# A change to a kernel

A Trainium2 kernel in raw Bass. Each change is traced through the code before it is run; then its result is given, and at the end why.

## The inputs

From the reference program:

~~~python
D_MODEL = 1024
BATCH = 1
SEQ = 1024
DEPTH = 1
DEC_BATCH = 8
DEC_SEQ = 4
PAST_LEN = 4096
PAGE_SIZE = 128
N_META = 16
MIX_WIDTH = D_MODEL
GLA_HEADS = 4
GLA_DV = MIX_WIDTH // 2 // GLA_HEADS
GLA_DK = GLA_DV // 2
GLA_GATE_RANK = 16
GLA_TAU = 16.0
GLA_CHUNK = 64
MLA_HEADS = 8
MLA_DV = MIX_WIDTH // 2 // MLA_HEADS
MLA_NOPE = 64
MLA_ROPE = 32
MLA_Q_LORA = 384
MLA_KV_LORA = 256
MLA_SCALE = (MLA_NOPE + MLA_ROPE) ** -0.5
ROPE_BASE = 10000.0
Q_BLOCK = 128
D_FF = 2816
CONV_W = 3
DN_ALPHA = (2.0 * DEPTH) ** 0.25
DN_BETA = (8.0 * DEPTH) ** -0.25
NORM_EPS = 1e-5
NEG_INF = -1e30
IN_SIZES = (GLA_HEADS * GLA_DK, GLA_HEADS * GLA_DK, GLA_HEADS * GLA_DV, GLA_HEADS * GLA_DV,
            GLA_GATE_RANK, MLA_Q_LORA, MLA_KV_LORA, MLA_ROPE)
IN_OFFSETS = tuple(int(o) for o in np.cumsum(IN_SIZES)[:-1])
IN_COLS = int(sum(IN_SIZES))
V_START = 2 * GLA_HEADS * GLA_DK
V_END = V_START + GLA_HEADS * GLA_DV
kernel_name = 'hymba_gla_mla_deepnorm_step'
~~~

The reference program's inputs, by name, type and shape:

~~~text
x_prompt: float32 [1, 1024, 1024]
x_sample: float32 [8, 4, 1024]
cache_ckv: float32 [320, 128, 256]
cache_krope: float32 [320, 128, 32]
page_table: int32 [8, 32]
state_gla: float32 [8, 4, 64, 128]
state_conv: float32 [8, 2, 2816]
meta_tokens: float32 [16, 1024]
ln_emb_g: float32 [1024]
ln_emb_b: float32 [1024]
w_in: float32 [1024, 2224]
w_gate_up: float32 [16, 256]
b_gate: float32 [256]
gla_norm_g: float32 [128]
mla_q_norm_g: float32 [384]
mla_kv_norm_g: float32 [256]
w_uq: float32 [384, 768]
w_uk: float32 [256, 512]
w_uv: float32 [256, 512]
w_o: float32 [1024, 1024]
ln1_g: float32 [1024]
ln1_b: float32 [1024]
w_ffn_in: float32 [1024, 5632]
conv_w: float32 [3, 2816]
conv_b: float32 [2816]
w_down: float32 [2816, 1024]
ln2_g: float32 [1024]
ln2_b: float32 [1024]
~~~

## The kernel

This version passes the check below. Parts that the changes do not touch are left out, as marked.

~~~python
from contextlib import ExitStack
import numpy as np
import concourse.bass as bass
from concourse import mybir
ALU = mybir.AluOpType
ACT = mybir.ActivationFunctionType
AX = mybir.AxisListType
F32 = mybir.dt.float32
F32R = mybir.dt.float32r
I32 = mybir.dt.int32
P = 128
D = 1024
KC = D // P
SEQ = 1024
N_META = 16
DEC_B, DEC_T = 8, 4
NS = DEC_B * DEC_T
T = NS + N_META + SEQ
ROWS0 = NS + N_META
NT = 1 + SEQ // P
# ... lines 21 to 26 left out
MH, NOPE, ROPE, VD = 8, 64, 32, 64
QD = NOPE + ROPE
QL, KVL = 384, 256
MLA_SCALE = QD ** -0.5
DFF = 2816
# ... lines 32 to 43 left out
C_ID, C_COS, C_SIN, C_CM, C_SN, C_SEG = 0, 128, 272, 416, 544, 608
# ... lines 45 to 47 left out
def shape_constants():
# ... lines 49 to 51 left out
    half = ROPE // 2
# ... lines 53 to 77 left out
    w[:, SEQ:] = np.tile(c[0:32, C_CM:C_CM + 32], (4, 1))
    lane = (np.arange(P) % 8).astype(np.float32).reshape(P, 1)
    return c, g, s, w, lane
def build(nc, ins, outs):
    with ExitStack() as ctx:
        base = 16512
        limit = 229344 - base
        def at(name, shape, off, dt=F32):
            n = int(np.prod(shape[1:])) * 4
            assert off + n <= limit, (name, off, n, limit)
            return nc.alloc_sbuf_tensor_at(name, list(shape), dt, offset=base + off)
        def sem(name):
            return ctx.enter_context(nc.semaphore(name))
        ps = ctx.enter_context(nc.psum_tensor("ps", [P, 8, 512], F32))
# ... lines 92 to 101 left out
        E0 = 14688
# ... lines 103 to 156 left out
        def dve_settle(ins):
            steps["dve"] += 1
            ins.then_inc(dve_step, 1)
            nc.vector.wait_ge(dve_step, steps["dve"])
        def pool_settle(ins):
            steps["pool"] += 1
            ins.then_inc(pool_step, 1)
            nc.gpsimd.wait_ge(pool_step, steps["pool"])
        def act_settle(ins):
            steps["act"] += 1
            ins.then_inc(act_step, 1)
# ... lines 168 to 188 left out
        def load_x(sp, n):
# ... lines 190 to 193 left out
            if i == 0:
                sp.dma_start(xs[n % XS][0:NS, :], ins["x_sample"].rearrange("b t d -> (b t) d")).then_inc(x_loaded[n % XS], 16)
                sp.dma_start(xs[n % XS][NS:ROWS0, :], ins["meta_tokens"]).then_inc(x_loaded[n % XS], 16)
            else:
                sp.dma_start(xs[n % XS][:, :], ins["x_prompt"][0, P * (i - 1):P * i, :]).then_inc(x_loaded[n % XS], 16)
        def x_count(n):
            return 16 * (n // XS + 1) + (16 if AB_TILES[n] == 0 else 0)
        def load_w(sp, s):
# ... lines 202 to 204 left out
            sp.dma_start(w_raw[W_SLOT[s]][:, :, 0:n],
                         ins["w_in"][:, c:c + n].rearrange("(k p) n -> p k n", p=P)).then_inc(w_loaded[W_SLOT[s]], 16)
# ... lines 207 to 215 left out
        def sp_ab(sp):
            load_x(sp, 0)
            for t, name in ((lng, "ln_emb_g"), (lnb, "ln_emb_b")):
                sp.dma_start(t[:, :], ins[name].rearrange("(a d) -> a d", a=1).broadcast_to((P, D))).then_inc(gain_loaded, 16)
# ... lines 220 to 224 left out
            sp.dma_start(consts[:, P:C_N], ins["c_f32"][:, P:C_N]).then_inc(const_loaded, 16)
            sp.dma_start(gmask[:, :], ins["c_mask"]).then_inc(const_loaded, 16)
            sp.dma_start(kvg[:, :], ins["mla_kv_norm_g"].rearrange("(a d) -> a d", a=1).broadcast_to((P, KVL))).then_inc(const_loaded, 16)
# ... lines 228 to 231 left out
            sp.dma_start(lane[:, :], ins["c_lane"]).then_inc(const_loaded, 16)
            sp.dma_start(ptab[:, :], ins["page_table"].rearrange("b (w q) -> (b w) q", q=16)).then_inc(const_loaded, 16)
# ... lines 234 to 241 left out
            sp.dma_start(wgu[:, :], ins["w_gate_up"]).then_inc(gla_loaded, 16)
            sp.dma_start(scanm[:, :], ins["c_scan"]).then_inc(gla_loaded, 16)
# ... lines 244 to 455 left out
        def act_ab(act):
            act.dma_start(ident, ins["c_f32"][:, 0:P]).then_inc(ident_loaded, 16)
# ... lines 458 to 558 left out
        t_x = at("t_x", [P, 2, T], O_DECAY)
        t_b = at("t_b", [P, 2, T], O_DECAY + 8576)
        t_a = at("t_a", [P, 2, T], O_GATE)
        t_e = at("t_e", [P, 2, T], O_GATE + 8576)
        lane = at("lane", [P, 1], O_DECAY)
        ptab = at("ptab", [2 * DEC_B, 16], O_DECAY + 64, I32)
        pagef = at("pagef", [2 * DEC_B, 16, 8], O_DECAY + 128)
        row_at = at("row_at", [P, 2 * DEC_B, 4], 3520, I32)
        rope_at = at("rope_at", [P, 2 * DEC_B], 3776, I32)
        first_row = at("first_row", [P, 2 * DEC_B], 3840)
        scanm = at("scanm", [P, T], O_GATE + 8576)
        aT = at("aT", [RANK, T], O_GATE + 12864)
        wgu = at("wgu", [RANK, 256], 5440)
# ... lines 572 to 578 stand in the diff
        qbz = at("qbz", [P, 2, DEC_B, ROWS0], E0 + 14912)
        ogb = [at(f"ogb{i}", [P, 2, 2, GV], o) for i, o in enumerate((E0 + 17984, E0 + 47168))]
        sq_junk = at("sq_junk", [P, GV], E0 + 49216)
# ... lines 582 to 612 left out
        mult, add, sub = ALU.mult, ALU.add, ALU.subtract
        U_BANKS = ((2, 3, 7), (4, 5, 6))
        RUNS = ((0, NS, DEC_T), (NS, ROWS0, N_META), (ROWS0, T, CH))
# ... lines 616 to 618 left out
        def sp_c(sp):
            sp.wait_ge(group_done, last_group[7] + 1)
            for m in range(2):
                sp.dma_start(s_in[:, m, :, :], ins["state_gla"][:, 2 * m:2 * m + 2, :, :]
# ... lines 623 to 772 left out
        def dve_c(dve):
# ... lines 774 to 795 left out
            def states(i):
                for c in range(2):
# ... lines 798 to 801 left out
                    for m in range(2):
                        last = nc.vector.scalar_tensor_tensor(
                            out=sst[(n + 1) % 4][:, m, :], in0=sst[n % 4][:, m, :], scalar=ebl[:, m, 9 + n:10 + n],
                            in1=ps[:, 2 + c, P * m:P * m + P], op0=mult, op1=add)
# ... lines 806 to 829 left out
            for m in range(2):
                dve.wait_ge(u_done, m + 1)
                for b in range(DEC_B):
                    nc.vector.scalar_tensor_tensor(
                        out=s_in[:, m, b, :], in0=s_in[:, m, b, :], scalar=ebl[:, m, b:b + 1],
                        in1=ps[:, U_BANKS[m][b // 4], GV * (b % 4):GV * (b % 4) + GV], op0=mult, op1=add)
# ... lines 836 to 846 left out
        def pool_c(pool):
            for i in range(NT):
                r = rows(i)
                pool.wait_ge(osum_ready, i + 1)
                pool_settle(nc.gpsimd.tensor_scalar(orow[0:r, i % 2, 4:8], orow[0:r, i % 2, 0:4], 1.0 / GV, EPS, mult, add))
# ... lines 852 to 858 left out
            pool.wait_ge(state_ready, 2 + 16)
            pool.dma_start(outs["gla_prompt"][0].rearrange("(m h) d e -> (h d) m e", m=2),
# ... lines 861 to 869 stand in the diff
        v_h = at("v_h", [P, SEQ // P, 512], E0 + 139200)
        v_tail = at("v_tail", [N_META, 512], E0 + 155584)
        w_uk = at("w_uk_sb", [P, 2, 512], E0 + 25600)
        w_uv_p = at("w_uv_p", [P, 2, 512], E0 + 29696)
        w_ukT = at("w_ukT", [NOPE, MH, 2, P], E0 + 161728)
# ... lines 875 to 881 stand in the diff
        mla_loaded = sem("mla_loaded")
        prep_done = sem("prep_done")
# ... lines 884 to 889 left out
        waiting = [("v", j) for j in range(SEQ // P)] + [("vt", 0)]
        blocks = [("kn", hp, b) for b in range(3) for hp in range(4)]
        reach = {("v", j): tile_of(NS + P * (j + 1)) for j in range(SEQ // P)}
# ... lines 893 to 914 left out
        def out_of_psum(eng, key):
            eng.wait_ge(prep_act, act_at[index[key] + 1])
            if dve_at[index[key] + 1]:
                eng.wait_ge(prep_dve, dve_at[index[key] + 1])
        def sp_d(sp):
            sp.wait_ge(group_done, len(groups))
            sp.dma_start(w_uk[:, :, :], ins["w_uk"].rearrange("(k p) n -> p k n", p=P)).then_inc(mla_loaded, 16)
            sp.wait_ge(u_done, 2)
            sp.dma_start(w_uv_p[:, :, :], ins["w_uv"].rearrange("(k p) n -> p k n", p=P)).then_inc(mla_loaded, 16)
            sp.wait_ge(state_ready, 2)
            sp.wait_ge(state_stored, 32)
            sp.dma_start(w_uq[:, :, :, :], ins["w_uq"].rearrange("(k p) (h d) -> p k h d", p=P, d=QD)).then_inc(mla_loaded, 16)
# ... lines 927 to 1111 left out
        def wait_group_out(eng, g):
            eng.wait_ge(pt_act, group_out_at[g][0])
            if group_out_at[g][1]:
                eng.wait_ge(pt_dve, group_out_at[g][1])
# ... lines 1116 to 1347 left out
        def slot_free(eng, z):
            if z == 0:
                eng.wait_ge(prep_done, index[("ckv", NT - 1)] + 1)
                eng.wait_ge(latent_stored, 96)
            if z == 1:
                eng.wait_ge(score_done, N_ATT)
            if z >= SLOTS:
                eng.wait_ge(spv_done, z - SLOTS + 1 + (z - SLOTS) // 8 + 1)
# ... lines 1356 to 1373 left out
        def sp_e(sp):
            sp.wait_ge(prep_done, index[("qn", 3, 2)] + 1)
            sp.dma_start(wide[:, :], ins["c_wide"]).then_inc(mla_loaded, 16)
# ... lines 1377 to 1379 left out
            sp.dma_start(w_uv[:, :, :], ins["w_uv"].rearrange("(k p) n -> p k n", p=P)).then_inc(mla_loaded, 16)
# ... lines 1381 to 1400 left out
        def wait_turn_out(eng, n):
            z, t = divmod(n, N_TURN)
            if turn_engine(n) == "act":
                eng.wait_ge(past_act, 4 * z + t // 2 + 1)
            else:
                eng.wait_ge(past_dve, 5 * z + t // 2 + 1)
# ... lines 1407 to 1496 left out
        def take_out(eng, copy, t, z, n):
            eng.wait_ge(past_turned, n + 1)
            if z >= 2:
                eng.wait_ge(ss_done, z - 2 + (z - 2) // 8 + 2)
# ... lines 1501 to 1559 left out
        def wo_low_part(dve, n):
            k = W_ORDER[n]
            dve.wait_ge(wo_high, n + 1)
            nc.vector.tensor_tensor(wo_lo[:, k, :], wo_raw[:, k, :], wo_hi(k).bitcast(F32), sub).then_inc(wo_split, 1)
# ... lines 1564 to 1572 left out
        def dve_e(dve):
            dve.wait_ge(o_out, N_JOBS)
            dve.wait_ge(latent_stored, 96)
            def maxes(k):
# ... lines 1577 to 1581 left out
                if s is None:
                    dve_settle(nc.vector.tensor_tensor(x, x, consts[:, C_SN + NS * g:C_SN + NS * g + NS], add))
# ... lines 1584 to 1596 left out
            def accumulate(k):
# ... lines 1598 to 1603 left out
                else:
                    last = nc.vector.scalar_tensor_tensor(out=l, in0=sst_m[:, k - 1, M_L:M_L + 1], scalar=a,
                                                          in1=sst_m[:, k, M_SUM:M_SUM + 1], op0=mult, op1=add)
# ... lines 1607 to 1611 left out
                else:
                    last = nc.vector.scalar_tensor_tensor(out=o, in0=o, scalar=a, in1=ps[:, 7, 0:KVL], op0=mult, op1=add)
# ... lines 1614 to 1620 left out
            for k in range(n + 1):
# ... lines 1622 to 1630 left out
                if k >= 1:
                    accumulate(k - 1)
                if k < n and s_steps[k][1] is not None and z + 1 < SETS:
# ... lines 1634 to 1644 stand in the diff
        wo_read = sem("wo_read")
        cat_high = sem("cat_high")
        cat_split = sem("cat_split")
        mix_done = sem("mix_done")
        h1_ready = sem("h1_ready")
        h1_stored = [sem(f"h1_stored{i}") for i in range(2)]
# ... lines 1651 to 1656 stand in the diff
        HALF = (T - FIRST_UP) // 2
        SUB = ((0, 266), (266, 264))
        N_META_UP = 4
# ... lines 1660 to 1663 left out
        def frows(i):
            return rows(F_TILES[i])
        def up_spans(i):
            if F_TILES[i]:
                return ((fcol(i), 0, P),)
            return ((FIRST_UP, 0, NS), (FIRST_UP + NS, FIRST_UP + NS, ROWS0))
        def sp_f(sp):
# ... lines 1671 to 1673 left out
            for t, name in ((lng, "ln1_g"), (lnb, "ln1_b")):
                sp.dma_start(t[:, :], ins[name].rearrange("(a d) -> a d", a=1).broadcast_to((P, D))).then_inc(gain_loaded, 16)
            for i in range(XS):
                sp.wait_ge(h_stored[i], 16 * (3 if i == 0 else 2))
            for i in range(NT):
                if i == 1:
                    sp.wait_ge(so_turned, 3)
                if i >= 2:
                    sp.wait_ge(h1_stored[i % 2], 16 * (i // 2))
                    sp.wait_ge(h1_turned, 2 * (i - 1))
                r = frows(i)
                sp.dma_start(hr[i % 2][0:r, :], h_res[fcol(i):fcol(i) + r, :]).then_inc(hr_loaded[i % 2], 16)
        def cat_hi(act, i):
            if i == 1:
                act.wait_ge(spv_done, N_S)
            if i >= 2:
                act.wait_ge(mix_done, 2 * (i - 1))
# ... lines 1691 to 1701 stand in the diff
                for h in range(2):
                    act.wait_ge(h1_turned, 2 * i + h + 1)
                    for c, a, b in up_spans(i):
# ... lines 1705 to 1710 stand in the diff
            for i in range(NT - 2):
                cat_hi(act, i + 2)
                h1_hi(i)
# ... lines 1714 to 1719 left out
        def dve_f(dve):
            for j in range(4, KC):
                wo_low_part(dve, j)
            def h1_lo(i):
                for h in range(2):
                    dve.wait_ge(h1_high, 2 * i + h + 1)
                    for c, a, b in up_spans(i):
                        last = nc.vector.tensor_tensor(h1T_lo[:, 4 * h:4 * h + 4, c:c + b - a],
                                                       ps[:, 4 + h, :].rearrange("p (k t) -> p k t", k=4)[:, :, a:b],
                                                       h1T_hi[:, 4 * h:4 * h + 4, c:c + b - a].bitcast(F32), sub)
                    last.then_inc(h1_split, 1)
            def tile_sum(i):
                r = frows(i)
                x = hr[i % 2][0:r, :]
                dve.wait_ge(mix_done, 2 * (i + 1))
                dve.wait_ge(hr_loaded[i % 2], 16 * (i // 2 + 1))
                b = mix_bank(i)
                dve_settle(nc.vector.scalar_tensor_tensor(out=x, in0=x, scalar=ALPHA,
                                                          in1=ps[0:r, b:b + 2, :].rearrange("p b c -> p (b c)"),
                                                          op0=mult, op1=add))
                norm_stats(i, r, x).then_inc(stats_done, 1)
            def tile_norm(i):
                r = frows(i)
                dve.wait_ge(rstd_done, NT + i + 1)
                norm_apply(i, r, hr[i % 2][0:r, :]).then_inc(h1_ready, 1)
            cat_lo(dve, 1)
            dve.wait_ge(gain_loaded, 64)
            for i in range(NT - 1):
                tile_sum(i)
                if i + 2 < NT:
                    cat_lo(dve, i + 2)
# ... lines 1751 to 1762 stand in the diff
                k = W_ORDER[n]
                c = slice(512 * h, 512 * h + 512)
                return mm3(ps[:, mix_bank(i) + h, :], [x[i % 2][:, k, :] for x in (cs_hi, cs_lo)],
                           [wo_hi(k)[:, c], wo_lo[:, k, c]], n == 0, n == KC - 1)
            def first_mix():
                pe.wait_ge(cat_split, 1)
                for n in range(KC):
                    pe.wait_ge(wo_split, n + 1)
                    for h in range(2):
                        last = mix_part(0, n, h)
                        if n == KC - 1:
                            last.then_inc(mix_done, 1)
            def mix(i):
                pe.wait_ge(cat_split, i + 1)
                if i >= 2:
                    pe.wait_ge(stats_done, NT + i - 1)
                for h in range(2):
                    for n in range(KC):
                        last = mix_part(i, n, h)
                    last.then_inc(mix_done, 1)
                    if i == 1 and h == 0:
                        decode_values(pe)
            def turn(i):
                r = frows(i)
                pe.wait_ge(h1_ready, i + 1)
# ... lines 1788 to 1793 stand in the diff
                    last.then_inc(h1_turned, 1)
            def last_mix():
                i = NT - 1
                pe.wait_ge(cat_split, NT)
                for n in range(KC):
                    for h in range(2):
                        last = mix_part(i, n, h)
                        if n == KC - 1:
                            last.then_inc(mix_done, 1)
# ... lines 1803 to 1813 left out
            pe.wait_ge(h1_split, 2 * (NT - 1))
# ... lines 1815 to 1817 left out
        def pool_f(pool):
            for i in range(NT):
                r = frows(i)
                x = hr[i % 2][0:r, :]
# ... lines 1822 to 1824 left out
                pool.dma_start(h1_res[fcol(i):fcol(i) + r, :], x).then_inc(h1_stored[i % 2], 16)
# ... lines 1826 to 1828 left out
        a11, a21 = f_raw[0][:, :, 0, :], f_raw[0][:, :, 1, :]
        a12, a22 = f_raw[1][:, :, 0, :], f_raw[1][:, :, 1, :]
# ... lines 1831 to 1846 stand in the diff
        gap_lo = at("gap_lo", [P, 4, T], E0 + 162240)
        GAP = slice(FIRST_UP + HALF, T)
# ... lines 1849 to 1854 stand in the diff
        old_out = sem("old_out")
# ... lines 1856 to 1863 stand in the diff
        op_high = sem("op_high")
        op_split = sem("op_split")
# ... lines 1866 to 1870 left out
        ext_old = sem("ext_old")
        g_done = sem("g_done")
# ... lines 1873 to 1879 stand in the diff
        S_OF = (0, 2, 2, 3, 0, 4, 0)
        def product_count(c, q):
# ... lines 1882 to 1891 left out
        def quarter(x, j, n):
            c = FIRST_UP + HALF * n
            return x[:, 4 * j:4 * j + 4, c:c + HALF]
# ... lines 1895 to 1901 stand in the diff
        def load_unit(sp, c, h):
            w = ins["w_ffn_in"].rearrange("(k p) (u f) -> p k u f", p=P, u=2)
            for u in range(2):
                sp.dma_start(f_raw[h][:, :, u, :], w[:, 4 * h:4 * h + 4, u, bass.ds(c * P, P)]).then_inc(f_loaded[h], 16)
        def store_gated(sp, c):
# ... lines 1907 to 1917 stand in the diff
            with sp.Fori(1, FC - 1) as c:
                sp.wait_ge(s_done, 4 * c)
# ... lines 1920 to 1924 left out
            sp.wait_ge(h1_turned, 2 * NT)
# ... lines 1926 to 1928 left out
        def up_part(pe, u, b, h):
# ... lines 1930 to 1932 left out
            for k in range(4):
                last = mm3(ps[:, 3 * u + b, 0:n], [x[h][:, k, u, :] for x in (f_hi, f_lo)],
                           [x[:, 4 * h + k, c0:c0 + n] for x in (h1T_hi, h1T_lo)],
                           h == 0 and k == 0, h == 1 and k == 3)
            return last
        def pe_g(pe):
            for j in range(6):
                if j == 0:
                    pe.wait_ge(old_loaded, 16)
                    pe.wait_ge(stats_done, 2 * NT)
                for c in range(4 * j, min(4 * j + 4, FC)):
                    last = nc.tensor.transpose(ps[:, 6 + j // 3, 64 * (j % 3) + 16 * (c % 4):64 * (j % 3) + 16 * (c % 4) + 16],
                                               old_rows[:, P * c:P * c + P], ident[0:16, 0:16])
            last.then_inc(old_turned, 1)
            def product(c, q):
                pe.wait_ge(op_split, split_count(c, q))
                if T_READY[q]:
                    pe.wait_ge(t_split, T_READY[q])
# ... lines 1951 to 1960 left out
                for s, (c0, n) in enumerate(SUB):
                    for k in range(4):
                        (ah, al), (bh, bl) = (op_hi[q][:, k, :], op_lo[q][:, k, :]), b_part(q, h1T_hi, h1T_lo, k, c0, n)
# ... lines 1964 to 1969 left out
            pe.wait_ge(h1_split, 2 * NT)
# ... lines 1971 to 1980 left out
        def high(act, c, h):
            act.wait_ge(f_loaded[h], 32 * c + 32)
            nc.scalar.activation(f_hi[h][:, :, :, :], f_raw[h][:, :, :, :], ACT.Copy).then_inc(op_high, 1)
        def op_high_part(act, c, q):
            if q in (0, 4, 6):
                act.wait_ge(f_loaded[0 if q == 0 else 1], 32 * c + 32)
            else:
                act.wait_ge(s_done, 4 * c - 4 + S_OF[q])
            nc.scalar.activation(op_hi[q][:, :, :], OP_OF[q], ACT.Copy).then_inc(op_high, 1)
# ... lines 1990 to 1999 left out
        def act_g(act):
            act.wait_ge(old_turned, 1)
            flat = oldT[:, :, :, :].rearrange("p c b j -> p (c b j)")
            nc.scalar.activation(flat[:, 0:192], ps[:, 6, 0:192], ACT.Copy)
# ... lines 2004 to 2014 stand in the diff
            act.wait_ge(a_mm, 1)
            nc.scalar.activation(ext[:, 0:EXT].rearrange("p (b j) -> p b j", b=DEC_B)[:, :, 2:],
                                 ps[:, 0, 0:NS].rearrange("p (b t) -> p b t", b=DEC_B), ACT.Copy)
# ... lines 2018 to 2029 stand in the diff
                act.wait_ge(prod_done, product_count(c - 1, 6))
                op_high_part(act, c, 6)
# ... lines 2032 to 2036 left out
                if more:
                    op_high_part(act, c + 1, 0)
                silu(act, c - 1)
                if more:
                    for q in range(1, 4):
                        act.wait_ge(prod_done, product_count(c, q))
                        op_high_part(act, c + 1, q)
# ... lines 2044 to 2048 left out
                nc.scalar.activation(ext[:, 0:EXT].rearrange("p (b j) -> p b j", b=DEC_B)[:, :, 2:],
                                     ps[:, 0, 0:NS].rearrange("p (b t) -> p b t", b=DEC_B), ACT.Copy)
                nc.scalar.activation(ext[:, EXT:EXT + 232], ps[:, 0, 34:266], ACT.Copy)
                nc.scalar.activation(ext[:, EXT + 232:EXT + 496], ps[:, 1, 0:264], ACT.Copy).then_inc(x_out, 1)
                if more:
                    op_high_part(act, c + 1, 4)
                    act.wait_ge(prod_done, product_count(c, 5))
                    op_high_part(act, c + 1, 5)
# ... lines 2057 to 2063 left out
        def low(dve, c, h):
            dve.wait_ge(op_high, 2 * c + (h + 1))
            nc.vector.tensor_tensor(f_lo[h][:, :, :, :], f_raw[h][:, :, :, :], f_hi[h][:, :, :, :].bitcast(F32),
                                    sub).then_inc(op_split, 1)
# ... lines 2068 to 2077 stand in the diff
            else:
                dve.wait_ge(conv_dve, 2 * c + 1)
            nc.vector.scalar_tensor_tensor(out=conv[:, :], in0=ext[:, j:j + LC],
                                           scalar=vcol[:, bass.ds(c + V_ROWS["conv_w"] + j * FC, 1)],
                                           in1=conv[:, :], op0=mult, op1=add).then_inc(conv_dve, 1)
        def gated_up(dve, c):
# ... lines 2084 to 2087 left out
            n = (NS + SEQ) // 2
            nc.vector.tensor_tensor(gst[:, 0, 0:NS].rearrange("p (b t) -> p b t", b=DEC_B),
                                    conv[:, 0:EXT].rearrange("p (b j) -> p b j", b=DEC_B)[:, :, 0:DEC_T],
                                    up[:, 0, 0:NS].rearrange("p (b t) -> p b t", b=DEC_B), mult)
            m = HALF - NS - N_META_UP
# ... lines 2093 to 2139 stand in the diff
                op_low_part(dve, c, 6)
                if more:
                    op_low_part(dve, c + 1, 0)
# ... lines 2143 to 2145 left out
                for s, (c0, n) in enumerate(SUB):
                    last = nc.vector.tensor_tensor(u2[:, c0:c0 + n], ps[:, 2 + s, 0:n], p1[:, c0:c0 + n], add)
                last.then_inc(acc_out, 1)
                if more:
                    sums(dve, c + 1)
                gated_up(dve, c - 1)
                dve.wait_ge(prod_done, product_count(c, 3))
                for s, (c0, n) in enumerate(SUB):
                    last = nc.vector.tensor_tensor(u3[:, c0:c0 + n], ps[:, 2 + s, 0:n], p1[:, c0:c0 + n], add)
                last.then_inc(acc_out, 1)
                dve.wait_ge(acc_out, acc_count(c, U3))
                for s, (c0, n) in enumerate(SUB):
                    last = nc.vector.tensor_tensor(up[:, 1, c0:c0 + n], ps[:, 4 + s, 0:n], u3[:, c0:c0 + n], add)
                last.then_inc(acc_out, 1)
                if more:
                    for q in range(1, 5):
                        op_low_part(dve, c + 1, q)
# ... lines 2163 to 2167 left out
                for s, (c0, n) in enumerate(SUB):
                    e = EXT + 496 + c0
                    last = nc.vector.tensor_tensor(ext[:, e:e + n], ps[:, 4 + s, 0:n], u2[:, c0:c0 + n], add)
                last.then_inc(acc_out, 1)
                if more:
                    op_low_part(dve, c + 1, 5)
# ... lines 2174 to 2176 left out
                for s, (c0, n) in enumerate(SUB):
                    last = nc.vector.tensor_tensor(up[:, 0, c0:c0 + n], ps[:, 2 + s, 0:n], p1[:, c0:c0 + n], add)
                last.then_inc(acc_out, 1)
            with dve.Fori(1, FC - 1) as c:
                body(c, True)
            body(FC - 1, False)
            late_tap(dve, FC - 1, 1)
# ... lines 2184 to 2209 stand in the diff
                pool.wait_ge(x_out, ext_count(c))
                if not (isinstance(c, int) and c == 0):
                    pool.wait_ge(acc_out, acc_count(c, C12))
                nc.gpsimd.tensor_copy(newT[:, bass.ds(c, 1), 0:16].rearrange("p a (b j) -> p (a b) j", b=DEC_B), e[:, :, 4:6])
                nc.gpsimd.tensor_copy(newT[:, bass.ds(c, 1), 16:18].rearrange("p a j -> p (a j)"),
                                      ext[:, EXT + SEQ:EXT + SEQ + 2]).then_inc(new_kept, 1)
# ... lines 2216 to 2228 left out
        d_raw = [at(f"d_raw{i}", [P, D], o) for i, o in enumerate((6400, 10496, E0 + 8192, E0 + 12288))]
        d_hi = [at(f"d_hi{i}", [P, D], o, F32R) for i, o in enumerate((E0, E0 + 113312, E0 + 24576))]
        d_lo = [at(f"d_lo{i}", [P, D], o, F32R) for i, o in enumerate((E0 + 4096, E0 + 117408, E0 + 28672))]
# ... lines 2232 to 2235 left out
        yd = at("yd", [NS, D], E0 + 36864)
        y = [at(f"y{i}", [P, D], E0 + 152512 + 4096 * i) for i in range(6)]
        new_rows = at("new_rows", [18, DFF], E0 + 177088)
        ln2g = at("ln2g", [P, D], E0 + 188352)
        ln2b = at("ln2b", [P, D], E0 + 192448)
# ... lines 2241 to 2260 left out
        def load_d(sp, m):
            g, k = h_steps[m]
            c, n = step_cols(g)
            sp.dma_start(d_raw[m % RAW][:, :], ins["w_down"][P * k:P * k + P, :]).then_inc(d_loaded[m % RAW], 16)
# ... lines 2265 to 2275 left out
        def step_low(dve, m):
# ... lines 2277 to 2280 left out
            nc.vector.tensor_tensor(d_lo[m % SPL][:, :], d_raw[m % RAW][:, :], d_hi[m % SPL][:, :].bitcast(F32),
                                    sub).then_inc(d_split, 1)
        Y_LOAD_AT = {(0, 4): 0, (0, 6): 1, (0, 8): 2, (1, 4): 3, (1, 6): 4, (1, 8): 5, (1, 12): 6, (2, 4): 7, (2, 6): 8}
        def sp_h(sp):
# ... lines 2285 to 2288 left out
            for i in range(2):
                sp.wait_ge(h1_stored[i], 16 * (5 - i))
            for t, name in ((ln2g, "ln2_g"), (ln2b, "ln2_b")):
                sp.dma_start(t[:, :], ins[name].rearrange("(a d) -> a d", a=1).broadcast_to((P, D))).then_inc(gain_loaded, 16)
# ... lines 2293 to 2335 left out
        def dve_h(dve):
# ... lines 2337 to 2364 left out
            def tile_center(j):
# ... lines 2366 to 2370 left out
                nc.vector.scalar_tensor_tensor(out=x, in0=x, scalar=stat[0:r, 16 * j + 12:16 * j + 13],
                                               in1=ln2g[0:r, :], op0=sub, op1=mult).then_inc(dve_step, 1)
            def tile_scale(j):
# ... lines 2374 to 2377 left out
                nc.vector.scalar_tensor_tensor(out=x, in0=x, scalar=stat[0:r, 16 * j + 14:16 * j + 15],
                                               in1=ln2b[0:r, :], op0=mult, op1=add).then_inc(y_ready, 1)
# ... lines 2380 to 2557 left out
def kernel(**inputs):
# ... lines 2559 to 2565 left out
    ins = {n[3:]: nc.dram_tensor(n, a.shape, _mybir.dt.from_np(a.dtype), kind="ExternalInput").ap()
# ... lines 2567 to 2571 left out
~~~

## The check

Each version is built for the chip and then run in the instruction-level simulator with its race detector on. The run must end, and the outputs must be finite and agree with the reference within bounds. A version can fail by a data race, a semaphore race, a deadlock, NaN or inf, wrong values, a read of memory that it has not written, or a refusal by the build. The simulator fills memory that was never written with NaN and refuses most reads of bytes that still belong to an earlier tile.

## Change 1, to the kernel above

~~~diff
--- before.py
+++ after.py
@@ -572,7 +572,7 @@
         qb, kd = t_x, t_b
         s_in = at("s_in", [P, 2, DEC_B, GV], E0 + 93184)
         vz = [at(f"vz{i}", [ROWS0, 9, 2, GV], o) for i, o in enumerate((E0 + 30016, E0 + 55360))]
-        catT = at("catT", [P, KC, T], E0 + 68608)
+        catT = at("catT", [P, KC, T], E0 + 68640)
         att = [at(f"att{i}", [P, 2, 2, P], E0 + 4288 + 2048 * i) for i in range(2)]
         osb = [at(f"osb{i}", [P, 2, 2, GV], E0 + 8384 + 2048 * i) for i in range(2)]
         kdt = [at(f"kdt{i}", [P, 2, P], E0 + 12864 + 1024 * i) for i in range(2)]
@@ -861,9 +861,9 @@
                            sst[16 % 4][:, :, :]).then_inc(last_state_stored, 16)
         qT = at("qT", [P, MH, T], E0)
         kT = at("kT", [P, MH, T], E0 + 34304)
-        w_uq = at("w_uq_sb", [P, 3, MH, QD], E0 + 68608 + 17152)
-        w_uqn = at("w_uqn", [P, 3, MH, NOPE], E0 + 102912)
-        w_uqr = at("w_uqr", [P, 3, MH, ROPE], E0 + 102912 + 6144)
+        w_uq = at("w_uq_sb", [P, 3, MH, QD], E0 + 68640 + 17152)
+        w_uqn = at("w_uqn", [P, 3, MH, NOPE], E0 + 102944)
+        w_uqr = at("w_uqr", [P, 3, MH, ROPE], E0 + 102944 + 6144)
         w_uv = at("w_uv_sb", [P, 2, 512], E0 + 119296)
         cqT = at("cqT", [P, 3, T], E0 + 117760)
         ckvT = at("ckvT", [P, 2, T], E0 + 130624)
@@ -875,7 +875,7 @@
         probs = [at(f"probs{i}", [P, N_META + SEQ], E0 + 117760 + 4160 * i) for i in range(2)]
         ptb = [at(f"ptb{i}", [P, SEQ // P, P], E0 + 157632 + 4096 * i) for i in range(3)]
         pt_tail = [at(f"pt_tail{i}", [N_META, P], E0 + 116224 + 512 * i) for i in range(2)]
-        wide = at("wide", [P, SEQ + 32], E0 + 102912)
+        wide = at("wide", [P, SEQ + 32], E0 + 102944)
         rinv = at("rinv", [P, 2], 8960)
         rs = [at(f"rs{i}", [P, P], 9536 + 512 * i) for i in range(2)]
         rb = [at(f"rb{i}", [P, P], 10560 + 512 * i) for i in range(2)]
@@ -1634,11 +1634,12 @@
                     pack_rotary(z + 1)
                 if k < n:
                     maxes(k)
-        cs_hi = [at(f"cs_hi{i}", [P, KC, P], E0 + 102912 + 8192 * i, F32R) for i in range(2)]
-        cs_lo = [at(f"cs_lo{i}", [P, KC, P], E0 + 107008 + 8192 * i, F32R) for i in range(2)]
-        hr = [at(f"hr{i}", [P, D], E0 + o) for i, o in enumerate((123392, 119296))]
+        cs_hi = [at(f"cs_hi{i}", [P, KC, P], E0 + 102944 + 8192 * i, F32R) for i in range(2)]
+        cs_lo = [at(f"cs_lo{i}", [P, KC, P], E0 + 107040 + 8192 * i, F32R) for i in range(2)]
+        hr = [at(f"hr{i}", [P, D], E0 + o) for i, o in enumerate((123424, 119328))]
         h1T_hi = at("h1T_hi", [P, KC, T], E0 + 127936, F32R)
         h1T_lo = at("h1T_lo", [P, KC, T], E0 + 162240, F32R)
+        h1T = at("h1T", [P, KC, T], E0 + 68640)
         h1_res = nc.dram_tensor("h1_res", (T, D), F32, kind="Internal").ap()
         hr_loaded = [sem(f"hr_loaded{i}") for i in range(2)]
         wo_split = sem("wo_split")
@@ -1651,6 +1652,8 @@
         h1_turned = sem("h1_turned")
         h1_high = sem("h1_high")
         h1_split = sem("h1_split")
+        h1_raw = sem("h1_raw")
+        t_summed = sem("t_summed")
         F_TILES = list(range(1, NT)) + [0]
         FIRST_UP = N_META - 4
         UP = ((FIRST_UP, 354), (FIRST_UP + 354, 354), (FIRST_UP + 708, 352))
@@ -1691,11 +1694,13 @@
             if i == NT - 1:
                 act.wait_ge(so_out, 3)
             c = fcol(i)
-            nc.scalar.activation(cs_hi[i % 2][:, :, :], catT[:, :, c:c + P], ACT.Copy).then_inc(cat_high, 1)
+            r = frows(i)
+            nc.scalar.activation(cs_hi[i % 2][:, :, 0:r], catT[:, :, c:c + r], ACT.Copy).then_inc(cat_high, 1)
         def cat_lo(dve, i):
             c = fcol(i)
             dve.wait_ge(cat_high, i + 1)
-            nc.vector.tensor_tensor(cs_lo[i % 2][:, :, :], catT[:, :, c:c + P], cs_hi[i % 2][:, :, :].bitcast(F32),
+            r = frows(i)
+            nc.vector.tensor_tensor(cs_lo[i % 2][:, :, 0:r], catT[:, :, c:c + r], cs_hi[i % 2][:, :, 0:r].bitcast(F32),
                                     sub).then_inc(cat_split, 1)
         def act_f(act):
             def h1_hi(i):
@@ -1705,6 +1710,12 @@
                         last = nc.scalar.activation(h1T_hi[:, 4 * h:4 * h + 4, c:c + b - a],
                                                     ps[:, 4 + h, :].rearrange("p (k t) -> p k t", k=4)[:, :, a:b], ACT.Copy)
                     last.then_inc(h1_high, 1)
+                act.wait_ge(cat_split, i + 1)
+                for h in range(2):
+                    for c, a, b in up_spans(i):
+                        last = nc.scalar.activation(h1T[:, 4 * h:4 * h + 4, c:c + b - a],
+                                                    ps[:, 4 + h, :].rearrange("p (k t) -> p k t", k=4)[:, :, a:b], ACT.Copy)
+                    last.then_inc(h1_raw, 1)
             cat_hi(act, 1)
             latents_out(act)
             decode_out(act)
@@ -1751,12 +1762,13 @@
                 tile_norm(i)
                 if i >= 1:
                     h1_lo(i - 1)
+                if i >= 5:
+                    t_sums(dve, i - 5)
             low(dve, 0, 0)
             low(dve, 0, 1)
             tile_sum(NT - 1)
             h1_lo(NT - 2)
             tile_norm(NT - 1)
-            raw_block(dve, nc.vector, 0, 1)
             h1_lo(NT - 1)
         def pe_f(pe):
             def mix_part(i, n, h):
@@ -1788,6 +1800,7 @@
                 for h in range(2):
                     if i >= 1:
                         pe.wait_ge(h1_split, 2 * (i - 1) + h + 1)
+                        pe.wait_ge(h1_raw, 2 * (i - 1) + h + 1)
                     for k in range(4):
                         last = nc.tensor.transpose(ps[:, 4 + h, P * k:P * k + r],
                                                    hr[i % 2][0:r, P * (4 * h + k):P * (4 * h + k) + P], ident[0:r, 0:r])
@@ -1831,16 +1844,14 @@
         s_sum = [at(f"s_sum{i}", [P, 4, P], E0 + 113312 + 2048 * i)[:, :, :] for i in range(4)]
         op_hi = [at(f"op_hi{q}", [P, 4, P], E0 + 8192 + 4096 * q, F32R) for q in range(7)]
         op_lo = [at(f"op_lo{q}", [P, 4, P], E0 + 10240 + 4096 * q, F32R) for q in range(7)]
-        t_hi = [at(f"t_hi{j}", [P, 4, HALF], E0 + 36864 + 8480 * j, F32R) for j in range(4)]
-        t_lo = [at(f"t_lo{j}", [P, 4, HALF], E0 + 70784 + 8480 * j, F32R) for j in range(4)]
-        t_sum = [at(f"t_sum{j}", [P, 4, HALF], E0 + 70784 + 8480 * j) for j in range(4)]
-        b_raw = {(0, 0): at("b_raw00", [P, 4, HALF], E0 + 36864), (0, 1): at("b_raw01", [P, 4, HALF], E0 + 36864 + 16960),
-                 (1, 1): t_sum[2], (1, 0): t_sum[3]}
+        t_hi = [at(f"t_hi{j}", [P, 4 if j < 3 else 3, HALF], E0 + 36864 + 8480 * j, F32R) for j in range(4)]
+        t_lo = at("t_lo", [P, KC, T], E0 + 68640, F32R)
+        T_SLOT = ((0, 0), (1, 1), (0, 1), (1, 0))
         EXT = DEC_B * (DEC_T + 2)
         ext = at("ext", [P, EXT + 2 + SEQ], E0 + 104704)
         LC = EXT + SEQ
         conv = at("conv", [P, LC], E0 + 109024)
-        old_rows = at("old_rows", [2 * DEC_B, DFF], E0 + 70784)
+        old_rows = at("old_rows", [2 * DEC_B, DFF], E0 + 104704)
         oldT = at("oldT", [P, FC, DEC_B, 2], 2496)
         newT = at("newT", [P, FC, 18], E0 + 196544)
         gap_hi = at("gap_hi", [P, 4, T], E0 + 127936)
@@ -1849,6 +1860,7 @@
         u2, u3, p1 = gap_hi[:, 0, GAP], gap_hi[:, 1, GAP], gap_hi[:, 2, GAP]
         gst = gap_lo[:, 0:2, FIRST_UP + HALF:FIRST_UP + HALF + (NS + SEQ) // 2]
         up = gap_lo[:, 2:4, GAP]
+        t_hi3 = at("t_hi3", [P, KC, T], E0 + 127936, F32R)[:, 3, GAP]
         g_res = nc.dram_tensor("g_res", (FC, P, NS + SEQ), F32, kind="Internal").ap()
         old_loaded = sem("old_loaded")
         old_turned = sem("old_turned")
@@ -1856,8 +1868,6 @@
         f_loaded = [sem(f"f_loaded{i}") for i in range(2)]
         f_used = sem("f_used")
         a_mm = sem("a_mm")
-        t_dve = sem("t_dve")
-        t_pool = sem("t_pool")
         t_high = sem("t_high")
         t_split = sem("t_split")
         s_done = sem("s_done")
@@ -1873,7 +1883,7 @@
         g_stored = sem("g_stored")
         new_kept = sem("new_kept")
         B_OF = ((0, 0), 1, 0, 2, (1, 0), (1, 1), 3)
-        T_READY = (None, 2, 2, 4, None, None, 4)
+        T_READY = (None, 1, 2, 3, None, None, 4)
         ACC = (0, 2, 4, 2, 0, 4, 2)
         FIRST_IN = (True, True, True, False, False, False, False)
         OP_OF = (a11, s_sum[1], s_sum[0], s_sum[2], a12, s_sum[3], a22)
@@ -1895,7 +1905,10 @@
         def b_part(q, x_hi, x_lo, k, c, n):
             o = B_OF[q]
             if isinstance(o, int):
-                return [x[o][:, k, c:c + n] for x in (t_hi, t_lo)]
+                j, half = T_SLOT[o]
+                hi = t_hi3[:, c:c + n] if (o, k) == (3, 3) else t_hi[o][:, k, c:c + n]
+                c += FIRST_UP + HALF * half
+                return [hi, t_lo[:, 4 * j + k, c:c + n]]
             j, half = o
             c += FIRST_UP + HALF * half
             return [x[:, 4 * j + k, c:c + n] for x in (x_hi, x_lo)]
@@ -1907,11 +1920,11 @@
             sp.wait_ge(g_done, c + 1)
             sp.dma_start(g_res[bass.ds(c, 1), :, :].rearrange("a p (b t) -> p (a b) t", b=2), gst).then_inc(g_stored, 16)
         def sp_g(sp):
-            sp.wait_ge(cat_split, NT)
-            sp.dma_start(old_rows[:, :], ins["state_conv"].rearrange("b j f -> (b j) f")).then_inc(old_loaded, 16)
             sp.wait_ge(wo_read, 1)
             load_unit(sp, 0, 0)
             load_unit(sp, 0, 1)
+            sp.wait_ge(mix_done, 2 * NT)
+            sp.dma_start(old_rows[:, :], ins["state_conv"].rearrange("b j f -> (b j) f")).then_inc(old_loaded, 16)
             for h in range(2):
                 sp.wait_ge(op_split, h + 1)
                 load_unit(sp, 1, h)
@@ -2004,11 +2017,15 @@
             nc.scalar.activation(flat[:, 192:352], ps[:, 7, 0:160], ACT.Copy).then_inc(old_out, 1)
             act.wait_ge(mix_done, 2 * NT)
             def t_high_part(j):
-                nc.scalar.activation(t_hi[j][:, :, :], t_sum[j][:, :, :], ACT.Copy).then_inc(t_high, 1)
-            act.wait_ge(t_dve, 3)
+                x = quarter(h1T, *T_SLOT[j])
+                n = 4 if j < 3 else 3
+                last = nc.scalar.activation(t_hi[j][:, :, :], x[:, 0:n, :], ACT.Copy)
+                if j == 3:
+                    last = nc.scalar.activation(t_hi3, x[:, 3, :], ACT.Copy)
+                last.then_inc(t_high, 1)
+            act.wait_ge(t_summed, 20)
+            t_high_part(1)
             t_high_part(0)
-            act.wait_ge(t_dve, 4)
-            t_high_part(1)
             act.wait_ge(f_used, 1)
             op_high_part(act, 1, 0)
             op_high_part(act, 1, 1)
@@ -2018,12 +2035,12 @@
             nc.scalar.activation(ext[:, EXT:EXT + 320], ps[:, 0, 34:354], ACT.Copy)
             nc.scalar.activation(ext[:, EXT + 320:EXT + 674], ps[:, 1, 0:354], ACT.Copy)
             nc.scalar.activation(ext[:, EXT + 674:EXT + 1026], ps[:, 2, 0:352], ACT.Copy).then_inc(x_out, 1)
-            act.wait_ge(t_pool, 3)
-            t_high_part(3)
-            act.wait_ge(t_pool, 4)
+            op_high_part(act, 1, 2)
             t_high_part(2)
             act.wait_ge(prod_done, 1)
-            for q in range(2, 6):
+            op_high_part(act, 1, 3)
+            t_high_part(3)
+            for q in range(4, 6):
                 op_high_part(act, 1, q)
             tap(act, 0)
             def body(c, more):
@@ -2068,10 +2085,15 @@
         def op_low_part(dve, c, q):
             dve.wait_ge(op_high, split_count(c, q))
             nc.vector.tensor_tensor(op_lo[q][:, :, :], OP_OF[q], op_hi[q][:, :, :].bitcast(F32), sub).then_inc(op_split, 1)
-        def raw_block(eng, ops, j, n):
-            eng.wait_ge(h1_split, 2 * (NT - n))
-            ops.tensor_tensor(b_raw[j, n][:, :, :], quarter(h1T_hi, j, n).bitcast(F32), quarter(h1T_lo, j, n).bitcast(F32),
-                              add).then_inc(t_pool if j else t_dve, 1)
+        T_RANGES = ((48, 158), (158, 286), (286, 414), (414, 542), (FIRST_UP, 48))
+        def t_sums(dve, n):
+            a, b = T_RANGES[n]
+            b11, b12, b21, b22 = [h1T[:, 4 * j:4 * j + 4, a + HALF * h:b + HALF * h] for j in range(2) for h in range(2)]
+            dve.wait_ge(h1_raw, 2 * (n + 5))
+            for i, (out, x, y) in enumerate(((b11, b12, b11), (b12, b22, b12), (b22, b22, b11), (b21, b21, b22))):
+                if i >= 2:
+                    dve.wait_ge(t_summed, 4 * n + (1 if i == 2 else 3))
+                nc.vector.tensor_tensor(out, x, y, sub).then_inc(t_summed, 1)
         def late_tap(dve, c, j):
             if j:
                 dve.wait_ge(conv_act, 2 * c + 1)
@@ -2093,47 +2115,50 @@
             nc.vector.tensor_tensor(gst[:, 0, NS:NS + m], conv[:, EXT:EXT + m], up[:, 0, NS + N_META_UP:HALF], mult)
             nc.vector.tensor_tensor(gst[:, 0, NS + m:n], conv[:, EXT + m:EXT + n - NS], up[:, 1, 0:n - NS - m], mult)
             nc.vector.tensor_tensor(gst[:, 1, :], conv[:, EXT + n - NS:LC], up[:, 1, n - NS - m:HALF], mult).then_inc(g_done, 1)
-        def s_part(ops, i):
+        def s_part(i):
             out, x, y, op = ((s_sum[0], a21, a22, add), (s_sum[1], s_sum[0], a11, sub),
                              (s_sum[2], a11, a21, sub), (s_sum[3], a12, s_sum[1], sub))[i]
-            ops.tensor_tensor(out, x, y, op).then_inc(s_done, 1)
+            nc.vector.tensor_tensor(out, x, y, op).then_inc(s_done, 1)
         def sums(dve, c):
             for h in range(2):
                 dve.wait_ge(f_loaded[h], 32 * c + 32)
-            s_part(nc.vector, 0)
+            s_part(0)
             dve.wait_ge(s_done, 4 * c - 3)
-            s_part(nc.vector, 1)
-            s_part(nc.vector, 2)
+            s_part(1)
+            s_part(2)
             dve.wait_ge(s_done, 4 * c - 2)
-            s_part(nc.vector, 3)
+            s_part(3)
         def dve_g(dve):
             dve.wait_ge(h1_turned, 2 * NT)
             def t_low_part(j, n):
                 dve.wait_ge(t_high, n)
-                nc.vector.tensor_tensor(t_lo[j][:, :, :], t_sum[j][:, :, :], t_hi[j][:, :, :].bitcast(F32),
-                                        sub).then_inc(t_split, 1)
-            raw_block(dve, nc.vector, 0, 0)
+                lo, x = quarter(t_lo, *T_SLOT[j]), quarter(h1T, *T_SLOT[j])
+                if j < 3:
+                    last = nc.vector.tensor_tensor(lo, x, t_hi[j][:, :, :].bitcast(F32), sub)
+                else:
+                    nc.vector.tensor_tensor(lo[:, 0:3, :], x[:, 0:3, :], t_hi[3][:, :, :].bitcast(F32), sub)
+                    last = nc.vector.tensor_tensor(lo[:, 3, :], x[:, 3, :], t_hi3.bitcast(F32), sub)
+                last.then_inc(t_split, 1)
+            t_sums(dve, 3)
+            t_sums(dve, 4)
             dve.wait_ge(old_turned, 1)
-            dve.wait_ge(t_dve, 2)
-            nc.vector.tensor_tensor(t_sum[0][:, :, :], b_raw[0, 1][:, :, :], b_raw[0, 0][:, :, :], sub).then_inc(t_dve, 1)
-            dve.wait_ge(t_dve, 3)
-            dve.wait_ge(t_pool, 1)
-            nc.vector.tensor_tensor(t_sum[1][:, :, :], b_raw[1, 1][:, :, :], t_sum[0][:, :, :], sub).then_inc(t_dve, 1)
-            dve.wait_ge(t_dve, 4)
-            t_low_part(0, 1)
+            for i in range(2):
+                dve.wait_ge(h1_stored[i], 16 * (5 - i))
+            sums(dve, 1)
+            t_low_part(1, 1)
+            t_low_part(0, 2)
             op_low_part(dve, 1, 0)
             op_low_part(dve, 1, 1)
-            dve.wait_ge(t_pool, 3)
-            t_low_part(1, 2)
+            op_low_part(dve, 1, 2)
             dve.wait_ge(prod_done, 1)
             nc.vector.tensor_copy(up[:, 0, 0:354], ps[:, 3, 0:354]).then_inc(acc_out, 1)
             nc.vector.tensor_copy(up[:, 0, 354:HALF], ps[:, 4, 0:HALF - 354])
             nc.vector.tensor_copy(up[:, 1, 0:708 - HALF], ps[:, 4, HALF - 354:354])
             nc.vector.tensor_copy(up[:, 1, 708 - HALF:HALF], ps[:, 5, 0:352]).then_inc(acc_out, 1)
-            t_low_part(3, 3)
-            op_low_part(dve, 1, 2)
-            t_low_part(2, 4)
-            for q in range(3, 6):
+            t_low_part(2, 3)
+            op_low_part(dve, 1, 3)
+            t_low_part(3, 4)
+            for q in range(4, 6):
                 op_low_part(dve, 1, q)
             def body(c, more):
                 late_tap(dve, c - 1, 1)
@@ -2184,26 +2209,6 @@
             late_tap(dve, FC - 1, 0)
         def pool_g(pool):
             e = ext[:, 0:EXT].rearrange("p (b j) -> p b j", b=DEC_B)
-            raw_block(pool, nc.gpsimd, 1, 1)
-            pool.wait_ge(mix_done, 2 * NT)
-            raw_block(pool, nc.gpsimd, 1, 0)
-            for i in range(2):
-                pool.wait_ge(h1_stored[i], 16 * (5 - i))
-            pool.wait_ge(h1_turned, 2 * NT)
-            for h in range(2):
-                pool.wait_ge(f_loaded[h], 64)
-            s_part(nc.gpsimd, 0)
-            pool.wait_ge(s_done, 1)
-            s_part(nc.gpsimd, 1)
-            pool.wait_ge(t_dve, 4)
-            pool.wait_ge(t_pool, 2)
-            nc.gpsimd.tensor_tensor(t_sum[3][:, :, :], b_raw[1, 0][:, :, :], t_sum[1][:, :, :], sub).then_inc(t_pool, 1)
-            pool.wait_ge(t_dve, 2)
-            pool.wait_ge(t_pool, 1)
-            nc.gpsimd.tensor_tensor(t_sum[2][:, :, :], b_raw[1, 1][:, :, :], b_raw[0, 1][:, :, :], sub).then_inc(t_pool, 1)
-            s_part(nc.gpsimd, 2)
-            pool.wait_ge(s_done, 2)
-            s_part(nc.gpsimd, 3)
             pool.wait_ge(old_out, 1)
             nc.gpsimd.tensor_copy(e[:, :, 0:2], oldT[:, 0, :, :]).then_inc(ext_old, 1)
             def keep(c):
~~~

### Trace

1. Hunks in diff order.
 - catT, w_uq, w_uqn, w_uqr, wide, cs_hi, cs_lo and hr move up 32 bytes.
 - A new name `h1T` lies on catT's bytes. New semaphores are `h1_raw` and `t_summed`; `t_dve` and `t_pool` go.
 - cat_hi and cat_lo take `0:r` columns.
 - `h1_hi` gains a second pass over PSUM banks 4 and 5 into h1T.
 - dve_f calls `t_sums` and drops `raw_block`; `turn` waits on h1_raw.
 - t_hi[3] shrinks to 3 rows, t_lo becomes one tile over h1T, t_sum and b_raw go, old_rows moves to E0+104704, t_hi3 is new.
 - T_READY, b_part, the old_rows load, act_g's order and dve_g's order change. s_part becomes DVE only, and pool_g loses its sums.

2. Addresses, with T = 1072 and HALF = 530. catT is 8·1072·4 = 34304 bytes, so it covers E0+68640 to 102944. cs_hi0 is 102944–107040, cs_lo0 to 111136, cs_hi1 to 115232, cs_lo1 to 119328, hr[1] to 123424, hr[0] to 127520, and h1T_hi starts at 127936. No overlap arises there.

3. t_hi[3] starts at 36864 + 25440 = 62304 and holds 3·530·4 = 6360 bytes, ending at 68664. That is 24 bytes into t_lo, namely row k=0, columns 0 to 5. Is one of those used? FIRST_UP is 12, `quarter` starts at column 12, and b_part adds FIRST_UP. Nothing reads them, so this closes.

4. Does h1T overwrite catT too early? `act.wait_ge(cat_split, i + 1)` precedes the raw writes of tile i, and both cat reads of that tile are done by then. Tile 0 formerly read 128 columns; with `0:r` it reads 48, so it no longer reaches tile 1's overwritten columns. The mix still reads all 128 columns of cs_hi[0], but columns 48–127 hold tile i=6's data and feed only output rows beyond 48.

5. t_sums ranges. n=0 reads up to column 158+530 = 688, the end of i=4, and waits for h1_raw 10. n=1 ends at 816 (12), n=2 at 944 (14), n=3 at 1072 (16). n=4 takes 12–48 and 542–578 and waits for 18. The counts agree with two increments per tile, and the ranges cover 12–542.

6. Algebra. b11 becomes b12−b11 (T0) and b12 becomes b22−b12 (T2). Next b22 becomes b22−T0 (T1) after t_summed 4n+1, and b21 becomes b21−T1 (T3) after 4n+3. These are the old four sums. Operation 1 overwrites b12 that operation 0 read, and operation 2 overwrites b22 that operation 1 read. Both pairs are on VectorE, with no wait that covers the earlier operation, and in each the later operation itself reads exactly the view that it overwrites. The read-after-write pairs have semaphore waits.

7. T order. ACT writes high parts 1, 0, 2, 3 and DVE waits t_high 1, 2, 3, 4 in that order. B_OF gives q1→T1, q2→T0, q3→T2, q6→T3, and T_READY is 1, 2, 3, 4. t_lo is written in place after both ACT and DVE have h1T. t_hi3 takes h1T_hi row 3 in the gap, after `prod_done, 1`; u2, u3 and p1 use rows 0 to 2.

8. old_rows at 104704–115968 covers cs tiles, ext, conv, s_sum[0] and part of s_sum[1]. Its load waits for mix_done 18. `sums(dve, 1)` follows old_turned and both h1_stored waits. ACT's ext and conv writes follow old_turned, and Pool's follow old_out. Closed.

9. Deadlock? DVE at iteration i waits for h1_raw 2i, set by ACT's h1_hi(i−1), which needs cat_split i, already issued. turn(8) needs h1_raw 16 from h1_hi(7). sums(1) needs f_loaded 64, whose loads follow op_split 1 and 2 from dve_f. No cycle appears.

10. Who frees banks 4 and 5 now? Formerly `h1_lo` was the last reader, so h1_split covered them. Now ACT reads `ps[:, 4 + h, :]` again and signals only h1_raw. `turn(i)` waits `h1_raw, 2 * (i - 1) + h + 1`, at most 16 for i=8. Tile i=8's raw reads give 17 and 18, and no later transpose waits for those.

11. The next PE writer is unit 0: `ps[:, 3 * u + b, 0:n]` with u=1, b=1 and 2 is banks 4 and 5. Before it, pe_g waits old_loaded 16, stats_done 18 and `h1_split, 2 * NT`. h1_split 18 follows h1_lo(8), which follows h1_high 18. h1_high 18 is incremented in ACT's first pass, before the raw pass of tile 8. So h1_split 18 does not imply h1_raw 18.

12. Does another path order them? old_loaded comes from mix_done 18. stats_done comes from norm work earlier than turn(8). op_split 1 and 2 come from `low`, issued in dve_f before h1_lo(7). Of ACT's next steps after h1_hi(8), t_high and op_high of unit 1 feed unit 1, and old_out lets Pool write ext. The bodies of unit 0's PE lines (1971–1980) are left out, but they are unchanged and so cannot name h1_raw, a new semaphore. An indirect wait on later ACT work cannot be excluded; no need for one in the old code is visible.

13. The pair is therefore an ACT read of tile 8's columns in banks 4 and 5 against PE's unit-0 writes to columns 0–353 or 0–351 of the same banks. By the Trainium skill's PSUM page, a TensorE write and a ScalarE read of one bank × quadrant must be kept apart by a semaphore. In time the reads are short and PE may do bank 0's work first, so values would probably stay right, but nothing printed orders them.

14. A second place: `op_high_part(act, 1, 2)` moved ahead of `act.wait_ge(prod_done, 1)`. op_hi[2] is E0+16384–18432. q0 and q1, which end at 16384, had f_used 1; q2 onward had prod_done 1. If f_hi[1] or f_lo[1] lies there, unit 0's u=1 matmuls may still read it. The f_hi and f_lo offsets are left out, so this stays open; DVE's op_low_part(1, 2) moved in the same way.

15. Weighing. Sums, counts, aliases and deadlock checks close. The lost ordering is the last tile's raw PSUM read against unit 0's matmuls into banks 4 and 5, where h1_split 18 is too early a signal. The moved q2 split is a possible second fault of the same kind. The forecast is a data race reported by the detector, with a remaining chance that an unseen wait orders the banks.

Verdict before the run: it fails with a data race (chance of passing: 27 in 100).

### Result

The version read memory that it had not written, or went out of bounds.

~~~text
RuntimeError: Attempt to read data for sbuf tensor w_uv_sb_128 (id: 85) accessed memory that's potentially conflicting with
  - cs_lo1_177 (line 88, 
~~~

## Trying a fix

The message refuses a read of `w_uv_sb` because it shares bytes with `cs_lo1`; the rest of its list is cut. `w_uv` stayed at E0+119296 and ends at 123392. The change moved `cs_lo[1]` to 107040 + 8192 = E0+115232, and its 4096 bytes end at 119328, so 32 bytes overlap. `cat_lo(dve, 1)` writes it before `mix(1)` calls `decode_values(pe)`, likely the reader of `w_uv`. The repair must separate them. `hr` already moved by 32, and `hr[1]` had shared exactly the bytes of `w_uv`, so moving `w_uv` to 119328 restores the old packing; moving catT back would put `t_hi[3]` on used columns of `t_lo`. Separately, steps 10 to 13 found an unguarded read of banks 4 and 5, so `pe_g` also needs `h1_raw` at 18 before unit 0.

~~~diff
--- before.py
+++ after.py
@@ -865,5 +865,5 @@
         w_uqn = at("w_uqn", [P, 3, MH, NOPE], E0 + 102944)
         w_uqr = at("w_uqr", [P, 3, MH, ROPE], E0 + 102944 + 6144)
-        w_uv = at("w_uv_sb", [P, 2, 512], E0 + 119296)
+        w_uv = at("w_uv_sb", [P, 2, 512], E0 + 119328)
         cqT = at("cqT", [P, 3, T], E0 + 117760)
         ckvT = at("ckvT", [P, 2, T], E0 + 130624)
@@ -1982,4 +1982,5 @@
                 last.then_inc(prod_done, 1)
             pe.wait_ge(h1_split, 2 * NT)
+            pe.wait_ge(h1_raw, 2 * NT)
             for u, b in ((0, 0), (1, 1), (1, 2), (1, 0)):
                 last = up_part(pe, u, b, 0)
~~~

`w_uv` then covers E0+119328 to 123424, after `cs_lo[1]` and before `hr[0]`. The added wait asks for 18, which nine tiles supply, and ACT's last raw pass needs none of the unit 0 work behind that wait. A left-out tile starting at 123392 could collide with the moved `w_uv`. The early split of operand 2, named in step 14, may still meet unit 0's operands. Passing is somewhat more likely than not. Chance of passing: 66 in 100.

The patched version failed with a data race.

~~~text
PsumBankConflict: PSUM bank conflict (core 0): DVE READ(ps) and the earlier Activation READ(ps) both use PSUM bank 4, partitions 0-31, and nothing orders them: the earlier instruction is Activation instruction #637 and engine DVE is only synchronized with Activation instructions through #635. Two engines may not access one 2048-byte PSUM bank within the same 32-partition quadrant at the same time, reads included and whether or not their bytes overlap (here partitions 0-127 on Activation and 0-127 on DVE): the bank is one single-ported RAM per partition and the hardware does not arbitrate. On trn2 the NEFF runs to completion and NRT reports TRAINIUM_NC_ERROR_TYPE_PSUM_COLLISION (NRT_EXEC_COMPLETED_WITH_ERR, code 1004), a colliding read can return corrupted data and a colliding Activation or DVE write is mostly dropped; measured for every pairing of a PE write, an Activation read or write and a DVE read or write in one block, clean across quadrants and across banks. Order the two with a semaphore wait, or put them on different banks. (neuron-cc's scheduler fences such pairs, in a pass 
~~~

### A second try, on top of the first

The first fault is gone: the `w_uv_sb` refusal no longer appears, and another fault that it hid now shows. ACT's second pass in `h1_hi` reads bank 4, and DVE's `h1_lo` reads it too, waiting only for `h1_high`, which the first pass raises. The message says DVE has seen ACT only through #635, likely the first pass's bank 4 copy, while #637 is a later read. The change added that pass without ordering `h1_lo` after it; bank 5 has the same gap. `h1_lo` needs `h1_raw` at 2i+h+1; then `h1_split` also covers the raw reads. Step 14's slip is of the same kind: operand 2 of unit 1 now precedes `prod_done`, and its slot at E0+16384 likely holds a unit 0 operand, so the wait moves before it.

~~~diff
--- before.py
+++ after.py
@@ -1735,4 +1735,5 @@
                 for h in range(2):
                     dve.wait_ge(h1_high, 2 * i + h + 1)
+                    dve.wait_ge(h1_raw, 2 * i + h + 1)
                     for c, a, b in up_spans(i):
                         last = nc.vector.tensor_tensor(h1T_lo[:, 4 * h:4 * h + 4, c:c + b - a],
@@ -2037,7 +2038,7 @@
             nc.scalar.activation(ext[:, EXT + 320:EXT + 674], ps[:, 1, 0:354], ACT.Copy)
             nc.scalar.activation(ext[:, EXT + 674:EXT + 1026], ps[:, 2, 0:352], ACT.Copy).then_inc(x_out, 1)
+            act.wait_ge(prod_done, 1)
             op_high_part(act, 1, 2)
             t_high_part(2)
-            act.wait_ge(prod_done, 1)
             op_high_part(act, 1, 3)
             t_high_part(3)
~~~

ACT finishes both passes over a bank before DVE reads it, and the next transposes wait for `h1_split`. No cycle appears: the raw pass of tile i needs only `cat_split` i+1, issued before `h1_lo(i)`. Operand 2's low part follows its high part, hence `prod_done`. Unit 0 needs neither. Left-out overlaps or waits could still hide another race, so passing is likely but not sure. Chance of passing: 70 in 100.

The patched version passed the check.

The runs confirm both repairs: `w_uv` at E0+119328, and `h1_lo` waiting for `h1_raw`. The patch cures both, though not run on a chip. `h1_split` 18 now implies `h1_raw` 18, so the added wait in `pe_g`, and the one in `turn`, are spare. Holding operand 2 for `prod_done` rests on a guess at left-out offsets, and no run tested it alone. `t_high_part(2)`, with no such need shown, waits too.

## Why change 1 failed

The first rule is the check's own: most reads of bytes that now belong to another tile are refused, and this one was. `mix(1)` does `pe.wait_ge(cat_split, i + 1)`, which is 2, before it calls `decode_values(pe)`, the likely reader, so the overwrite comes first on every schedule. Before the change `cs_lo1` ended exactly where `w_uv` starts, and that packing alone protected the line.

The second rule is in the Trainium skill's PSUM page: two engines may not access one bank and quadrant at the same time, reads included. Before the change ACT read each of banks 4 and 5 in one pass that ended in the `h1_high` increment, so DVE's wait for it ordered the two engines.

A chip would be harmed too. Eight weights per partition would be replaced by low parts of `catT`, giving wrong values without an error. Colliding reads of a bank can return wrong data, and the run then ends with status 1004. Neither was run there.

The trace in hindsight. Step 2 went wrong. It ended "No overlap arises there", having compared the moved tiles only with each other and `h1T_hi`. `w_uv = at("w_uv_sb", [P, 2, 512], E0 + 119296)` stands as an unmoved context line just below the moved `w_uqr`, and 119296 is less than 119328. Step 15 repeats the error when it says that the alias checks close.

Steps 10 to 13 came near the second fault. Step 11 saw that `h1_high` is incremented before the raw pass, but drew from it only the pair of tile 8's reads against unit 0. The same early increment is also no order between DVE's read in `h1_lo` and ACT's raw read of the same bank. For i up to 5 another wait orders the two: before `h1_lo(i)`, DVE's `cat_lo(dve, i + 3)` waits for a `cat_high` that ACT raises after `h1_hi(i)`. From i = 6 on no such `cat_lo` is left. Step 13 cited the bank rule only for a TensorE write and a ScalarE read. The forecast of a data race thus names the class of the second result, not its pair, and not the first result.

The pair with unit 0 was never shown by a run: the first patch added a wait against it, and the patched version closes it. Step 14's early split of operand 2 was not confirmed by a run either. The patched version leaves the 24-byte overlap of step 3, and nothing printed reads those columns as `t_lo`, so closing it was right.

To carry over. When a change shifts tiles placed at hand-written offsets, compare each new byte range, at both ends, with that of every tile left in place whose time of use overlaps its own, including unchanged lines between the changed ones. When it adds a second read of a PSUM bank, check each wait that relied on the first read being the last, other engines' reads included.
